# A change to a kernel

A Trainium2 kernel in raw Bass. Each change is traced through the code before it is run; then its result is given, and at the end why.

## The reference

~~~python
import jax, jax.numpy as jnp
from jax import lax
import numpy as np
D_MODEL = 1024
BATCH = 1
SEQ = 512
DEPTH = 2
EXPAND = 2
E_WIDTH = EXPAND * D_MODEL
CONV_W = 3
CHUNK = 128
SG_HEADS = 8
SG_HEAD_DIM = E_WIDTH // SG_HEADS
N_MIXERS = 2
N_A = (DEPTH + 1) // 2
N_B = DEPTH // 2
EPS = 1e-6
kernel_name = "hybrid_shortconv_gmlp_adaln_encoder"
def _rmsnorm(x, g):
    xf = x.astype(jnp.float32)
    y = xf * lax.rsqrt(jnp.mean(xf * xf, axis=-1, keepdims=True) + EPS)
    return (y * g.astype(jnp.float32)).astype(x.dtype)
def _layernorm(x, g, b):
    xf = x.astype(jnp.float32)
    mu = jnp.mean(xf, axis=-1, keepdims=True)
    var = jnp.mean(jnp.square(xf - mu), axis=-1, keepdims=True)
    y = (xf - mu) * lax.rsqrt(var + EPS)
    return (y * g.astype(jnp.float32) + b.astype(jnp.float32)).astype(x.dtype)
def _modulation(c, w_mod, b_mod):
    m = jax.nn.silu(c) @ w_mod + b_mod
    shift, scale, gate = jnp.split(m, 3, axis=-1)
    return shift[:, None, :], scale[:, None, :], gate[:, None, :]
def _short_conv_mixer(h, w_in, w_conv, w_out):
    proj = h @ w_in
    z, bg, cg, xh = jnp.split(proj, 4, axis=-1)
    y = cg * xh
    yp = jnp.pad(y, ((0, 0), (1, 1), (0, 0)))
    y = (yp[:, :-2] * w_conv[:, 0] + yp[:, 1:-1] * w_conv[:, 1]
         + yp[:, 2:] * w_conv[:, 2])
    y = bg * y * jax.nn.silu(z)
    return y @ w_out
def _spatial_gating_mixer(h, w_in, ln_g, ln_b, w_s, b_s, w_out):
    bsz, s, _ = h.shape
    proj = h @ w_in
    z = proj[..., :E_WIDTH]
    uv = jax.nn.gelu(proj[..., E_WIDTH:], approximate=False)
    u, v = jnp.split(uv, 2, axis=-1)
    v = _layernorm(v, ln_g, ln_b)
    vc = v.reshape(bsz, s // CHUNK, CHUNK, SG_HEADS, SG_HEAD_DIM)
    sv = jnp.einsum('gpq,bnqge->bnpge', w_s, vc) + b_s.T[None, None, :, :, None]
    sv = sv.reshape(bsz, s, E_WIDTH)
    y = u * sv * jax.nn.silu(z)
    return y @ w_out
def setup_inputs(seed: int = 0) -> dict:
    key = jax.random.key(seed)
    ks = jax.random.split(key, 16)
    f32 = jnp.float32
    D, E = D_MODEL, E_WIDTH
    x = jax.random.normal(ks[0], (BATCH, SEQ, D), f32)
    c = jax.random.normal(ks[1], (BATCH, D), f32)
    norm_g = 1.0 + 0.05 * jax.random.normal(ks[2], (DEPTH, D), f32)
    w_mod = 0.2 * D ** -0.5 * jax.random.normal(ks[3], (DEPTH, D, 3 * D), f32)
    b_mod = 0.02 * jax.random.normal(ks[4], (DEPTH, 3 * D), f32)
    a_w_in = D ** -0.5 * jax.random.normal(ks[5], (N_A, D, 4 * E), f32)
    a_w_conv = CONV_W ** -0.5 * jax.random.normal(ks[6], (N_A, E, CONV_W), f32)
    a_w_out = E ** -0.5 * jax.random.normal(ks[7], (N_A, E, D), f32)
    b_w_in = D ** -0.5 * jax.random.normal(ks[8], (N_B, D, 3 * E), f32)
    b_ln_g = 1.0 + 0.05 * jax.random.normal(ks[9], (N_B, E), f32)
    b_ln_b = 0.02 * jax.random.normal(ks[10], (N_B, E), f32)
    b_w_s = CHUNK ** -0.5 * jax.random.normal(ks[11], (N_B, SG_HEADS, CHUNK, CHUNK), f32)
    b_b_s = 1.0 + 0.1 * jax.random.normal(ks[12], (N_B, SG_HEADS, CHUNK), f32)
    b_w_out = E ** -0.5 * jax.random.normal(ks[13], (N_B, E, D), f32)
    final_g = 1.0 + 0.05 * jax.random.normal(ks[14], (D,), f32)
    return {"x": x, "c": c, "norm_g": norm_g, "w_mod": w_mod, "b_mod": b_mod,
            "a_w_in": a_w_in, "a_w_conv": a_w_conv, "a_w_out": a_w_out,
            "b_w_in": b_w_in, "b_ln_g": b_ln_g, "b_ln_b": b_ln_b,
            "b_w_s": b_w_s, "b_b_s": b_b_s, "b_w_out": b_w_out,
            "final_g": final_g}
def reference(x, c, norm_g, w_mod, b_mod, a_w_in, a_w_conv, a_w_out,
              b_w_in, b_ln_g, b_ln_b, b_w_s, b_b_s, b_w_out, final_g):
    for i in range(DEPTH):
        shift, scale, gate = _modulation(c, w_mod[i], b_mod[i])
        h = _rmsnorm(x, norm_g[i]) * (1.0 + scale) + shift
        j = i // N_MIXERS
        if i % N_MIXERS == 0:
            y = _short_conv_mixer(h, a_w_in[j], a_w_conv[j], a_w_out[j])
        else:
            y = _spatial_gating_mixer(h, b_w_in[j], b_ln_g[j], b_ln_b[j],
                                      b_w_s[j], b_b_s[j], b_w_out[j])
        x = x + gate * y
    return _rmsnorm(x, final_g)
_drawn_inputs = setup_inputs
def setup_inputs(seed=0):
    import zlib
    import numpy as np
    out = dict(_drawn_inputs(seed))
    spreads = {}
    factors = {'norm_g': 5.288, 'b_mod': 3.064, 'b_ln_g': 45.952, 'b_ln_b': 189.746, 'b_b_s': 23.921}
    for name, (base, spread) in spreads.items():
        noise = np.random.default_rng([zlib.crc32(name.encode()), seed]).standard_normal(out[name].shape)
        drawn = base * np.exp(spread * noise) if base else spread * noise
        out[name] = __import__('jax').numpy.asarray(drawn.astype(out[name].dtype))
    for name, factor in factors.items():
        out[name] = (out[name] * factor).astype(out[name].dtype)
    return out
~~~

## The kernel

This version passes the check below. Parts that the changes do not touch are left out, as marked.

~~~python
from contextlib import ExitStack
import numpy as np
import concourse.bass as bass
from concourse import mybir
F32 = mybir.dt.float32
F32R = mybir.dt.float32r
ACT = mybir.ActivationFunctionType
ALU = mybir.AluOpType
P = 128
D = 1024
S = 512
E = 2048
KD = D // P
KE = E // P
NCH = S // P
HALF = S // 2
EPS = 1e-6
SLOT = 1024
RING = 4
N_RSQRT = 6
# ... lines 21 to 29 stand in the diff
W_AOUT = 8 * PAIRS
W_BV = W_AOUT + 4 * DPAIRS
W_BUZ = W_BV + 16
W_BOUT = W_BUZ + 4 * PAIRS
W_END = W_BOUT + 4 * DPAIRS
Q_END = 4 * DPAIRS + 4 * PAIRS + W_END
Q_MINUS_W = Q_END - W_END
START_ORDER = ["s0", "s0", "s0", "s0", 0, "s1", "s1", 2, "s1", "s1", 1, "s2", "s2", "s2", "s2", 3, "s3", "s3", 5, "s3",
               "s3", 4, "m0", 6, "m1", 7, "m2", "m3", 8, 9, 10]
S_AT = [[q for q, what in enumerate(START_ORDER) if what == f"s{kp}"] for kp in range(4)]
# ... lines 40 to 46 left out
C_BMOD = C_NORM + 2 * KD
C_C = C_BMOD + 6 * KD
C_LNG = C_C + KD
# ... lines 50 to 52 left out
N_COL = C_CONV + 3 * KE
def build(nc, stream, xt, cols_d, wst_d, bs_d, out):
    ctx = ExitStack()
    with ctx:
        def sb(name, shape, dt=F32):
            return ctx.enter_context(nc.sbuf_tensor(name, shape, dt))
        def sem(name):
            return ctx.enter_context(nc.semaphore(name))
        raw = sb("raw", [P, RING, SLOT])
        w_hi = sb("w_hi", [P, RING, SLOT], F32R)
        w_lo = sb("w_lo", [P, RING, SLOT], F32R)
        x = sb("x", [P, KD, S])
        h_hi = sb("h_hi", [P, KD, S], F32R)
# ... lines 66 to 73 stand in the diff
        bs_bc = sb("bs_bc", [P, 8 * P])
        tmp = sb("tmp", [P, 4, S])
        work = sb("work", [P, 2, S])
        ssum = sb("ssum", [P, S])
        term = sb("term", [P, 2, P])
        acc = sb("acc", [P, 2, S])
        cols = sb("cols", [P, N_COL])
        silu_c = sb("silu_c", [P, KD])
        mod = sb("mod", [P, 6 * KD])
        amp = sb("amp", [P, 2 * KD])
        small = sb("small", [P, 8, 4])
        bstat = sb("bstat", [P, NCH, 4, 6])
        mv = sb("mv", [P, NCH, 2])
        ident = sb("ident", [P, P])
        minus_half = sb("minus_half", [P, NCH])
# ... lines 89 to 97 stand in the diff
        blocks = sem("blocks")
        cols_in, x_in, ws_in, bs_in = sem("cols_in"), [sem(f"x_in{k}") for k in range(4)], sem("ws_in"), sem("bs_in")
        consts = sem("consts")
        sc_ready = sem("sc_ready")
        acc_used = sem("acc_used")
# ... lines 103 to 108 stand in the diff
        diag_ready, rstd_bc = sem("diag_ready"), sem("rstd_bc")
        rstd_copied = sem("rstd_copied")
        amp_ready = sem("amp_ready")
        h_scaled = sem("h_scaled")
        h_made, h_hi_cut, h_cut = sem("h_made"), sem("h_hi_cut"), sem("h_cut")
        cg_ready, xh_used, sz_ready, bg_used = sem("cg_ready"), sem("xh_used"), sem("sz_ready"), sem("bg_used")
        y_cut = sem("y_cut")
        x_updated = sem("x_updated")
        v_gelu, v_cut = sem("v_gelu"), sem("v_cut")
        u_gelu = sem("u_gelu")
        vn_cut, sv_done, sv_used = sem("vn_cut"), sem("sv_done"), sem("sv_used")
        z_silu = sem("z_silu")
        out_ready, out_sent = sem("out_ready"), sem("out_sent")
        dve_step = sem("dve_step")
        def q_round(q):
# ... lines 124 to 138 stand in the diff
                sp.dma_start(raw[:, q, :], stream[q, :, :]).then_inc(landed[q], 16)
            with sp.Fori(1, Q_END // RING) as r:
                for j in range(RING):
                    sp.wait_ge(consumed, RING * r + (j - RING + 1))
                    sp.dma_start(raw[:, j, :], stream[RING * r + j, :, :]).then_inc(landed[j], 16)
            for n in range(KD):
                half, k = n // DPAIRS, 2 * (n % DPAIRS)
                sp.wait_ge(out_ready, 2 * n + 2)
                at = slice(HALF * half, HALF * (half + 1))
                sp.dma_start(out[:, k:k + 2, at], x[:, k:k + 2, at]).then_inc(out_sent, 16)
            sp.wait_ge(out_sent, 16 * KD)
        @block.gpsimd
        def _(pool):
            pool.memset(ident[:, :], 0.0).then_inc(consts, 1)
            pool.memset(ones[:, :], 1.0).then_inc(consts, 1)
            pool.wait_ge(consts, 2)
            pool.affine_select(out=ident[:, :], in_=ident[:, :], compare_op=ALU.not_equal, fill=1.0, base=0,
# ... lines 156 to 161 stand in the diff
                if k == 0:
                    pool.wait_ge(rstd_copied, 1)
                    for kp in range(1, DPAIRS + 2):
                        if kp > 1:
                            kt = 2 * kp - 3
                            pool.wait_ge(h_hi_cut, kt + 1)
                            pool.wait_ge(h_cut, kt)
                            pool.tensor_tensor(h_lo[:, kt, :], tmp[:, kt % 4, :], h_hi[:, kt, :].bitcast(F32),
                                               ALU.subtract).then_inc(h_cut, 1)
                        for kt in (2 * kp, 2 * kp + 1):
                            if kt < KD:
                                if kt >= 4:
                                    pool.wait_ge(h_cut, kt - 3)
                                pool.tensor_tensor(tmp[:, kt % 4, :], x[:, kt, :], work[:, 1, :],
                                                   ALU.mult).then_inc(h_scaled, 1)
                if k in (0, 2):
                    pool.wait_ge(stat_sum, k + 1)
                    pool.memset(ssum[:, :], 0.0).then_inc(sq_added, 1)
        @block.scalar
# ... lines 181 to 187 stand in the diff
                    act.wait_ge(blocks, 2 * w - (2 * LEAD - FREE))
                act.activation(w_hi[:, slot[0], :], raw[:, slot[1], :], ACT.Copy).then_inc(hi_cut, 1)
            def cut_hi_start(w):
                q = START_ORDER.index(w)
                cut_hi(w, (w % 4, q % 4), q_round(q), first=w < LEAD)
# ... lines 193 to 195 left out
            def h_pair(layer, done, kp, at):
                h_tiles(layer, done, (2 * kp, 2 * kp + 1), at)
            def h_tiles(layer, done, tiles, at):
                for k in tiles:
                    act.wait_ge(h_scaled, done + k + 1)
                    act.activation(tmp[:, k % 4, at], tmp[:, k % 4, at], ACT.Identity,
                                   scale=amp[:, KD * layer + k:KD * layer + k + 1],
# ... lines 203 to 222 stand in the diff
                    cut_hi_start(0)
                    act.wait_ge(h_scaled, 2)
                    act.activation(work[:, 1, :], p_rstd[:, :], ACT.Copy).then_inc(rstd_copied, 1)
# ... lines 226 to 232 left out
            act.dma_start(rs_bc[:, :], wst_d[:, :]).then_inc(ws_in, 16)
            act.dma_start(bs_bc[:, :], bs_d[:, :]).then_inc(bs_in, 16)
            for u in range(2):
                act.wait_ge(blocks, FREE + 9)
                act.wait_ge(h_cut, KD)
                act.activation(tmp[:, 2 + u, :], pp[u][:, :], ACT.Copy).then_inc(cg_ready, 1)
            cut_hi_start(7)
# ... lines 240 to 246 stand in the diff
                for s in range(8):
                    q = A_Q0 + A_W_AT[s]
                    cut_hi(8 * i + (s + LEAD), ((s + LEAD) % 4, q % 4), 48 * i + q_round(q))
                    if s == 2:
                        act.wait_ge(y_cut, 2 * i + FREE)
                        for u in range(2):
                            act.wait_ge(blocks, 16 * i + (FREE + 2 + u + 1))
                            act.activation(tmp[:, 2 + u, :], pp[u][:, :], ACT.Copy).then_inc(cg_ready, 1)
                    if s == 6:
                        for u in range(2):
                            act.wait_ge(blocks, 16 * i + (FREE + 10 + u + 1))
                            act.activation(tmp[:, u, :], pp[u][:, :], ACT.Silu).then_inc(sz_ready, 1)
            def square_x(layer, j):
                for u in range(2):
                    act.wait_ge(x_updated, 2 * j + (X_STEPS * layer + FREE + u + 2))
                    act.wait_ge(sq_added, 2 * j + (SQ_START + SQ_STEPS * layer + 1))
                    act.activation(tmp[:, 2 + u, :], x[:, bass.ds(2 * j + u, 1), :], ACT.Square).then_inc(sq_ready, 1)
            def square_half(layer, half):
                for u in range(2):
                    act.wait_ge(x_updated, X_STEPS * layer + FREE + 1 + 6 + 2 * half + u + 1)
                    if half == 1:
                        act.wait_ge(stat_sum, 2 * layer + 2)
# ... lines 269 to 275 stand in the diff
                for s in range(4):
                    cut_hi_late(j + W_AOUT // 4, s)
# ... lines 278 to 284 stand in the diff
            cut_hi_late(last, 1)
            cut_hi_late(last, 2)
            h_pair(1, KD, 0, halves[0])
# ... lines 288 to 295 left out
            def v_gelus(c, sts, wait):
                for st in sts:
                    act.wait_ge(*wait(st))
                    act.activation(tmp[:, st, :], v_bank(st)[:, :], ACT.Gelu).then_inc(v_gelu, 1)
# ... lines 300 to 309 left out
            with act.Fori(0, PAIRS) as i:
# ... lines 311 to 318 left out
                for u in range(2):
                    act.wait_ge(blocks, 8 * i + (FREE + 2 * W_BUZ + 6 + u + 1))
                    act.activation(tmp[:, u, :], pp[u][:, :], ACT.Silu).then_inc(z_silu, 1)
# ... lines 322 to 329 left out
        def _(pe):
            for s in free_at_start["pe"]:
                pe.sem_inc(s, FREE)
            def unit(out, stationary, rhs_hi, rhs_lo, kts, first, last):
                for n, kt in enumerate(kts):
                    hi, lo = stationary(n)
                    pe.matmul(out, hi, rhs_hi(kt), start=first and n == 0, stop=False)
                    pe.matmul(out, hi, rhs_lo(kt), start=False, stop=False)
                    mm = pe.matmul(out, lo, rhs_hi(kt), start=False, stop=last and n == len(kts) - 1)
                return mm
            def weights(ring, u, width=256):
# ... lines 341 to 352 stand in the diff
            def half_sums(layer, half):
                pe.wait_ge(sq_added, SQ_START + SQ_STEPS * layer + 1 + 6 + half + 1)
                pe.wait_ge(sq_ready, KD + SQUARES * layer + 6 + 2 * half + 2)
                for st in range(2):
                    at = slice(HALF * half + P * st, HALF * half + P * (st + 1))
                    pe.matmul(p_half[half][:, st:st + 1], ssum[:, at], ones[:, 0:1], start=True, stop=False)
                    mm = pe.matmul(p_half[half][:, st:st + 1], work[:, 1, HALF + P * st:HALF + P * (st + 1)],
                                   ones[:, 0:1], start=False, stop=True)
                mm.then_inc(stat_sum, 1)
            def broadcast(out, n, at):
# ... lines 363 to 396 stand in the diff
                pe.wait_ge(consumed, START_ORDER.index(w) + 1)
                for u in range(2):
# ... lines 399 to 405 stand in the diff
            pe.wait_ge(xh_used, 2)
            for w in (6, 7):
                pe.wait_ge(consumed, START_ORDER.index(w) + 1)
                for u in range(2):
                    unit(pp[2 + u][:, :], weights(w % 4, u), rows(h_hi), rows(h_lo), range(4 * (w - 6), 4 * (w - 5)),
# ... lines 411 to 413 left out
            pe.wait_ge(sz_ready, 2 + FREE)
            with pe.Fori(1, PAIRS) as i:
                for s in range(8):
                    q = A_Q0 - 12 + A_W_AT[s + 8 - LEAD] if s < LEAD else A_Q0 + A_W_AT[s - LEAD]
                    pe.wait_ge(consumed, 12 * i + (q + 1))
                    if s == 0:
                        pe.wait_ge(sz_ready, 2 * i + FREE)
# ... lines 421 to 443 left out
            def last_out_product(layer, w0):
                for half in range(2):
                    for s in range(4):
                        out_slot(layer, w0, DPAIRS - 1, s)
                        for u in range(2):
                            if s == 0 and half == 1:
                                pe.wait_ge(x_updated, X_STEPS * layer + FREE + 6 + u)
                            mm = unit(pp[last_bank(layer, half) + u][:, 0:HALF], weights(s, u), rows(y_hi, halves[half]),
                                      rows(y_lo, halves[half]), range(4 * s, 4 * s + 4), s == 0, s == 3)
                            if half == 1:
                                mm.then_inc(blocks, 1)
                            elif s == 3:
                                mm.then_inc(half_done, 1)
# ... lines 457 to 472 stand in the diff
            def v_tile(st, s, n):
                kt = 2 * s + n
                left_hi, left_lo = (a[:, kt, P * st:P * (st + 1)] for a in (h_hi, h_lo))
                right_hi, right_lo = (a[:, s, S * n:S * (n + 1)] for a in (w_hi, w_lo))
                pe.matmul(v_bank(st)[:, :], left_hi, right_hi, start=kt == 0, stop=False)
                pe.matmul(v_bank(st)[:, :], left_hi, right_lo, start=False, stop=False)
                return pe.matmul(v_bank(st)[:, :], left_lo, right_hi, start=False, stop=kt == KD - 1)
            for half in range(2):
# ... lines 481 to 484 left out
                for s in range(4):
                    pe.wait_ge(consumed, W_BV + s + Q_MINUS_W + 1)
                    for n in range(2):
                        pe.wait_ge(h_cut, KD * (1 + half) + 2 * s + n + 1)
                        for st in (2 * half, 2 * half + 1):
                            mm = v_tile(st, s, n)
                            if half == 1 and n == 1:
                                mm.then_inc(blocks, 1)
                    if half == 0 and s == 1:
# ... lines 494 to 500 stand in the diff
                for s in range(4):
                    pe.wait_ge(consumed, 4 * c + (W_BV + s + Q_MINUS_W + 1))
                    for st in range(NCH):
                        if s == 0:
                            pe.wait_ge(v_gelu, 4 * c + (st - 3))
                        for n in range(2):
                            mm = v_tile(st, s, n)
                        if st % 2:
                            mm.then_inc(blocks, 1)
            pe.wait_ge(v_gelu, 14)
            with pe.Fori(0, PAIRS) as i:
                for s in range(4):
                    pe.wait_ge(consumed, 4 * i + (W_BUZ + s + Q_MINUS_W + 1))
# ... lines 514 to 518 left out
                    if s == 3:
                        pe.wait_ge(sv_used, 2 * i + 2)
                        for u in range(2):
# ... lines 522 to 532 stand in the diff
                             range(4 * (s % 2), 4 * (s % 2) + 4), s % 2 == 0, s % 2 == 1).then_inc(blocks, 1)
            pe.wait_ge(u_gelu, KE + FREE)
            with pe.Fori(0, DPAIRS - 1) as j:
                out_product(1, W_BOUT, j)
            pe.wait_ge(z_silu, KE + FREE)
# ... lines 538 to 544 stand in the diff
                dve.sem_inc(s, FREE)
            dve.sem_inc(x_updated, 1)
            at = [0]
            def step(ins):
                ins.then_inc(dve_step, 1)
                at[0] = at[0] + 1
                return at[0]
            def after(n):
                dve.wait_ge(dve_step, n)
            def loop(start, end, steps, body):
                base = at[0]
                with dve.Fori(start, end) as i:
                    at[0] = i * steps + (base - start * steps)
                    body(i)
                at[0] = base + (end - start) * steps
            def f32(ap):
                return ap.bitcast(F32)
            def cut_lo(n, slot):
                dve.wait_ge(hi_cut, n)
                dve.tensor_tensor(w_lo[:, slot[0], :], raw[:, slot[1], :], f32(w_hi[:, slot[0], :]),
                                  ALU.subtract).then_inc(consumed, 1)
            def cut_lo_start(w):
                cut_lo(CUT_ORDER.index(w) + 1, (w % 4, START_ORDER.index(w) % 4))
# ... lines 568 to 592 stand in the diff
            def mod_slot(rq, land, half, buf, used, wait_acc=None):
                dve.wait_ge(landed[rq], land)
                if wait_acc is not None:
                    dve.wait_ge(acc_used, wait_acc)
                if half:
                    dve.wait_ge(consumed, used)
                for n in range(4):
                    kt = 4 * half + n
                    w = raw[:, rq, 256 * n:256 * (n + 1)]
                    a = acc[:, buf, 0:256]
                    if kt == 0:
                        ins = dve.tensor_scalar(a, w, silu_c[:, kt:kt + 1], None, ALU.mult)
                    else:
                        if n:
                            after(at[0])
                        ins = dve.scalar_tensor_tensor(out=a, in0=w, scalar=silu_c[:, kt:kt + 1], in1=a,
# ... lines 609 to 617 left out
            def rsqrt(k, src, scale, n):
                dve.tensor_scalar(small[:, 0, 0:n], src, scale, EPS, ALU.mult, ALU.add).then_inc(var_ready, 1)
            def diagonals(k, n, first):
                dve.wait_ge(power_ready, k)
                for st in range(n):
                    ins = dve.tensor_scalar(work[:, 0, P * (first + st):P * (first + st + 1)], ident[:, :],
# ... lines 624 to 626 left out
                ins.then_inc(diag_ready, 1)
# ... lines 628 to 630 left out
            def scale_tile(k, rstd, where):
                dve.tensor_tensor(tmp[:, k % 4, where], x[:, k, where], rstd, ALU.mult).then_inc(h_scaled, 1)
            def cut_h_pair(done, kp, where):
                for k in (2 * kp, 2 * kp + 1):
                    cut_h_tile(done, k, where)
            def cut_h_tile(done, k, where):
# ... lines 637 to 657 stand in the diff
                if kp:
                    cut_lo_start((0, 1, 3, 4)[kp])
                dve.wait_ge(acc_used, kp + 1)
                k = 2 * kp
                n = step(dve.scalar_tensor_tensor(out=amp[:, k:k + 2], in0=p_small[:, 4 * kp:4 * kp + 2], scalar=1.0,
                                                  in1=cols[:, C_BMOD + KD + k:C_BMOD + KD + k + 2],
                                                  op0=ALU.add, op1=ALU.add))
# ... lines 665 to 667 left out
                dve.tensor_tensor(amp[:, k:k + 2], amp[:, k:k + 2], cols[:, C_NORM + k:C_NORM + k + 2],
                                  ALU.mult).then_inc(amp_ready, 1)
# ... lines 670 to 673 left out
                cut_h_tile(0, 2 * kp, ALL)
                if kp < 3:
                    start_tiles(kp + 1, 2, 3)
# ... lines 677 to 683 stand in the diff
                    mod_slot(q % 4, q_round(q), k % 2, k // 2, q, 4 if k % 2 == 0 else None)
                else:
                    q = A_Q0 + A_MOD_AT[k]
                    mod_slot(q % 4, 48 * i + q_round(q), k % 2, k // 2, 12 * i + q,
                             2 * i + (3 + k // 2) if k % 2 == 0 else None)
            def convolve(i, u, n, t):
                w = cols[:, bass.ds(2 * i + (C_CONV + KE * t + u), 1)]
# ... lines 691 to 760 left out
            def update_x(layer, j):
                for u in range(2):
# ... lines 763 to 765 left out
                    dve.scalar_tensor_tensor(out=xa, in0=pp[2 * layer + u][:, :], scalar=gate(layer, 2 * j + u), in1=xa,
                                             op0=ALU.mult, op1=ALU.add).then_inc(x_updated, 1)
                for u in range(2):
                    add_squares(layer, 2 * j + (u + 1), 2 * j + (u + 1), tmp[:, 2 + u, :], ALL)
            def update_half(layer, half):
                w = (W_AOUT, W_BOUT)[layer]
                for u in range(2):
# ... lines 773 to 777 left out
                    dve.scalar_tensor_tensor(out=xa, in0=pp[last_bank(layer, half) + u][:, 0:HALF],
                                             scalar=gate(layer, 6 + u), in1=xa,
                                             op0=ALU.mult, op1=ALU.add).then_inc(x_updated, 1)
                    if u == 0 and layer == 1:
                        add_half(layer, half)
            def add_half(layer, half):
                add_squares(layer, 6 + 2 * half + 1, 6 + half + 1, work[:, 1, 0:HALF], halves[half])
            def start_rstd(k, half):
# ... lines 786 to 792 stand in the diff
                in1=cols[:, C_NORM + KD:C_NORM + 2 * KD], op0=ALU.add, op1=ALU.mult)
            with dve.Fori(0, DPAIRS - 1) as j:
                for s in range(4):
# ... lines 796 to 866 left out
            def layer_b_uz(i):
# ... lines 868 to 883 left out
                for st in range(NCH):
                    after(k[st])
                    dve.scalar_tensor_tensor(out=vn_lo[:, :, P * st:P * (st + 1)], in0=vt[:, :, st, :],
                                             scalar=ln_rstd[:, st:st + 1],
                                             in1=f32(vn_hi[:, :, P * st:P * (st + 1)]),
                                             op0=ALU.mult, op1=ALU.subtract).then_inc(vn_cut, 1)
                n = []
                for u in range(2):
                    n.append(step(dve.scalar_tensor_tensor(
                        out=term[:, u, :], in0=rs_bc[:, bass.ds(P * i, P)],
                        scalar=cols[:, bass.ds(2 * i + (C_LNB + u), 1)], in1=bs_bc[:, bass.ds(P * i, P)],
# ... lines 895 to 907 stand in the diff
                    dve.wait_ge(sv_used, 2 * i + (2 + u + 1))
                    dve.wait_ge(u_gelu, 2 * i + (FREE + u + 1))
                    n.append(step(dve.tensor_tensor(work[:, u, :], work[:, u, :], tmp[:, 2 + u, :], ALU.mult)))
                cut_lo_late(i + W_BUZ // 4, 3)
                for u in range(2):
                    after(n[u])
# ... lines 914 to 920 stand in the diff
                    cut_lo_late(j + W_BOUT // 4, s)
                update_x(1, j)
            cut_lo_late(W_BOUT // 4 + DPAIRS - 1, 0)
            for half in range(2):
# ... lines 925 to 928 left out
                for k in range(KD):
                    xa = x[:, k, halves[half]]
                    dve.scalar_tensor_tensor(out=xa, in0=xa, scalar=cols[:, C_FG + k:C_FG + k + 1],
                                             in1=p_half[half][:, 0:HALF], op0=ALU.mult,
                                             op1=ALU.mult).then_inc(out_ready, 1)
def _slot(w, row, col, n_tiles, width):
    part = w[row:row + n_tiles * P, col:col + width].reshape(n_tiles, P, width)
    return part.transpose(1, 0, 2).reshape(P, n_tiles * width)
def _stream(w_mod, a_in, a_out, b_in, b_out):
# ... lines 938 to 941 left out
        for col in (2 * E, 3 * E, 0, E):
# ... lines 943 to 948 left out
        for col in (E, 0):
# ... lines 950 to 955 left out
    def start_slot(kp, j):
        parts = [_slot(w_mod[0], 256 * j, col + 256 * kp, 2, 256).reshape(P, 2, 256) for col in (D, 0)]
        return np.concatenate(parts, axis=2).reshape(P, SLOT)
# ... lines 959 to 972 left out
def kernel(x, c, norm_g, w_mod, b_mod, a_w_in, a_w_conv, a_w_out, b_w_in, b_ln_g, b_ln_b, b_w_s, b_b_s, b_w_out,
# ... lines 974 to 979 left out
    rows = [a["norm_g"], a["b_mod"], a["c"], a["b_ln_g"], a["b_ln_b"], a["final_g"], a["a_w_conv"][0].T]
# ... lines 981 to 993 left out
~~~

## The check

Each version is built for the chip and then run in the instruction-level simulator with its race detector on. The run must end, and the outputs must be finite and agree with the reference within bounds. A version can fail by a data race, a semaphore race, a deadlock, NaN or inf, wrong values, a read of memory that it has not written, or a refusal by the build. The simulator fills memory that was never written with NaN and refuses most reads of bytes that still belong to an earlier tile. The race detector takes semaphore waits and drains, with what follows from them, as order. Queue order serves between TensorE's matmuls and transposes, except in the row-tile case below; on another engine it does not order a compute instruction's write after an earlier compute instruction's read, whatever the distance. It also counts as data races, when nothing orders them, two engines on one PSUM bank and 32-partition quadrant, reads included; two matmuls from different row tiles of one tiling mode into one bank and quadrant; and two Pool instructions in which different Q7 cores both read or both write the same 16 partitions, the cores being counted from each operand's start partition. A wait on an engine's compute instruction covers its earlier compute instructions. Most reads of SBUF or PSUM bytes last written under another tensor's name are refused, padding included.

## Change 1, to the kernel above

~~~diff
--- before.py
+++ after.py
@@ -21,9 +21,10 @@
 X_STEPS = KD + 2 + 1
 SQUARES = KD + 2
 SQ_STEPS = 1 + 6 + 2
-SQ_START = KD - 1
+SQ_START = 5
+DIRECT = ((3, 5), (5,), (5,), (5,))
 FREE = 2
-WARM = (16, 14, 8)
+WARM = (15, 0, 8)
 LEAD = 3
 PAIRS = KE // 2
 DPAIRS = KD // 2
@@ -66,8 +67,7 @@
         h_lo = sb("h_lo", [P, KD, S], F32R)
         y_hi = sb("y_hi", [P, KE, S], F32R)
         y_lo = sb("y_lo", [P, KE, S], F32R)
-        ws_hi = sb("ws_hi", [P, 8 * P], F32R)
-        ws_lo = sb("ws_lo", [P, 8 * P], F32R)
+        ws = sb("ws", [P, 8, 2, P], F32R)
         vn_hi = sb("vn_hi", [P, 2, S], F32R)
         vn_lo = sb("vn_lo", [P, 2, S], F32R)
         rs_bc = sb("rs_bc", [P, 8 * P])
@@ -89,9 +89,9 @@
         ones = sb("ones", [P, P])
         ones_r = sb("ones_r", [P, P], F32R)
         pp = [ctx.enter_context(nc.psum_tensor(f"pp{b}", [P, S], F32)) for b in range(4)]
-        p_small = ctx.enter_context(nc.psum_tensor("p_small", [P, S], F32))
-        p_rstd = ctx.enter_context(nc.psum_tensor("p_rstd", [P, S], F32))
-        p_sv = [ctx.enter_context(nc.psum_tensor(f"p_sv{u}", [P, S], F32)) for u in range(2)]
+        p_aux = ctx.enter_context(nc.psum_tensor("p_aux", [P, 4, S], F32))
+        p_small, p_rstd = p_aux[:, 0, :], p_aux[:, 1, :]
+        p_pair = [p_aux[:, 2 + u, :] for u in range(2)]
         landed = [sem(f"landed{j}") for j in range(RING)]
         consumed = sem("consumed")
         hi_cut = sem("hi_cut")
@@ -103,6 +103,8 @@
         ws_hi_cut, ws_cut = sem("ws_hi_cut"), sem("ws_cut")
         rs_summed = sem("rs_summed")
         sq_ready = sem("sq_ready")
+        sq_odd = sem("sq_odd")
+        direct_done = sem("direct_done")
         sq_added = sem("sq_added")
         stat_sum, var_ready, power_ready = sem("stat_sum"), sem("var_ready"), sem("power_ready")
         half_done = sem("half_done")
@@ -124,15 +126,18 @@
             return 16 * (q // RING + 1)
         ALL = slice(0, S)
         halves = [slice(0, HALF), slice(HALF, S)]
+        def x_squared(k):
+            return tmp[:, k, :] if k < 4 else (rs_bc, bs_bc)[k // 2 - 2][:, S * (k % 2):S * (k % 2 + 1)]
         def last_bank(layer, half):
             return 2 * ((layer + 1 + half) % 2)
         def v_bank(st):
             return pp[(st + 2) % 4]
-        p_half = [p_rstd, p_sv[0]]
+        p_half = [p_rstd, p_pair[0]]
         free_at_start = {"act": [sz_ready, u_gelu, z_silu], "pe": [sv_done, blocks], "dve": [bg_used, y_cut, x_updated, v_cut]}
         block = ctx.enter_context(nc.Block())
         @block.sync
         def _(sp):
+            sp.dma_start(cols[:, :], cols_d[:, :]).then_inc(cols_in, 16)
             for k in range(4):
                 sp.dma_start(x[:, 2 * k:2 * k + 2, :], xt[:, 2 * k:2 * k + 2, :]).then_inc(x_in[k], 16)
             for q in range(RING):
@@ -156,6 +161,12 @@
                                pattern=[[-1, P]], channel_multiplier=1).then_inc(consts, 1)
             pool.memset(minus_half[:, :], -0.5).then_inc(consts, 1)
             pool.wait_ge(consts, 4)
+            for n, k in enumerate((3, 5)):
+                pool.wait_ge(sq_ready, k + 1)
+                if n:
+                    pool.wait_ge(sq_odd, n)
+                pool.tensor_tensor(work[:, 0, :], work[:, 0, :] if n else x_squared(1), x_squared(k),
+                                   ALU.add).then_inc(sq_odd, 1)
             for k in range(N_RSQRT):
                 pool.wait_ge(var_ready, k + 1)
                 pool.tensor_tensor(small[:, 2, :], small[:, 0, :], minus_half[:, :], ALU.pow).then_inc(power_ready, 1)
@@ -181,7 +192,6 @@
         def _(act):
             for s in free_at_start["act"]:
                 act.sem_inc(s, FREE)
-            act.dma_start(cols[:, :], cols_d[:, :]).then_inc(cols_in, 16)
             def cut_hi(w, slot, land, first=False):
                 act.wait_ge(landed[slot[1]], land)
                 if not first:
@@ -203,20 +213,17 @@
                                    bias=mod[:, 3 * KD * layer + k:3 * KD * layer + k + 1]).then_inc(h_made, 1)
                     act.wait_ge(h_made, done + k + 1)
                     act.activation(h_hi[:, k, at], tmp[:, k % 4, at], ACT.Copy).then_inc(h_hi_cut, 1)
+            act.wait_ge(cols_in, 16)
+            act.activation(silu_c[:, :], cols[:, C_C:C_C + KD], ACT.Silu).then_inc(sc_ready, 1)
             for k in range(KD):
                 act.wait_ge(x_in[k // 2], 16)
-                if k >= 4:
-                    act.wait_ge(sq_added, 1 + k % 2)
-                act.activation(tmp[:, k % 4, :], x[:, k, :], ACT.Square).then_inc(sq_ready, 1)
-                if k == 1:
-                    act.wait_ge(cols_in, 16)
-                    act.activation(silu_c[:, :], cols[:, C_C:C_C + KD], ACT.Silu).then_inc(sc_ready, 1)
+                act.activation(x_squared(k), x[:, k, :], ACT.Square).then_inc(sq_ready, 1)
             for kp, before, after in ((0, [0], [2]), (1, [1], []), (2, [3], [5]), (3, [4], [6])):
                 if kp == 0:
                     act.wait_ge(consts, 3)
                     act.wait_ge(power_ready, 1)
                     act.wait_ge(sq_added, SQ_START)
-                    for st in range(NCH):
+                    for st in range(2):
                         ins = act.activation(work[:, 0, P * st:P * (st + 1)], ident[:, :], ACT.Copy,
                                              scale=small[:, 2, st:st + 1])
                     ins.then_inc(diag_ready, 1)
@@ -240,7 +247,7 @@
             cut_hi_start(8)
             for u in range(2):
                 act.wait_ge(blocks, FREE + 10 + u + 1)
-                act.activation(tmp[:, u, :], p_sv[u][:, :], ACT.Silu).then_inc(sz_ready, 1)
+                act.activation(tmp[:, u, :], p_pair[u][:, :], ACT.Silu).then_inc(sz_ready, 1)
             cut_hi_start(9)
             cut_hi_start(10)
             with act.Fori(1, PAIRS) as i:
@@ -269,7 +276,8 @@
                     act.activation(work[:, 1, HALF * u:HALF * (u + 1)], x[:, 6 + u, halves[half]],
                                    ACT.Square).then_inc(sq_ready, 1)
             act.wait_ge(ws_in, 16)
-            act.activation(ws_hi[:, :], rs_bc[:, :], ACT.Copy).then_inc(ws_hi_cut, 1)
+            act.activation(ws[:, :, 0, :], rs_bc[:, :].rearrange("q (h p) -> q h p", p=P),
+                           ACT.Copy).then_inc(ws_hi_cut, 1)
             act.wait_ge(consts, 3)
             act.activation(ones_r[:, :], ones[:, :], ACT.Copy).then_inc(ws_hi_cut, 1)
             with act.Fori(0, DPAIRS - 1) as j:
@@ -278,7 +286,7 @@
                 square_x(0, j)
             act.wait_ge(rs_summed, 1)
             for n in range(2):
-                act.activation(rs_bc[:, n * S:(n + 1) * S], p_sv[n][:, :], ACT.Copy).then_inc(sv_used, 1)
+                act.activation(rs_bc[:, n * S:(n + 1) * S], p_pair[n][:, :], ACT.Copy).then_inc(sv_used, 1)
             last = W_AOUT // 4 + DPAIRS - 1
             cut_hi_late(last, 0)
             square_half(0, 0)
@@ -341,12 +349,12 @@
                 return lambda n: tuple(a[:, ring, width * n + P * u:width * n + P * (u + 1)] for a in (w_hi, w_lo))
             def rows(a, at=ALL):
                 return lambda kt: a[:, kt, at]
-            def mod_columns(pairs, used):
+            def mod_columns(pairs, used, begun=False):
                 pe.wait_ge(consumed, used)
                 for col, parts in pairs:
                     for n, part in enumerate(parts):
-                        mm = pe.matmul(p_small[:, col:col + 1], part, ones[:, 0:1], start=n == 0,
-                                       stop=n == len(parts) - 1)
+                        mm = pe.matmul(p_small[:, col:col + 1], part, ones[:, 0:1], start=n == 0 and not begun,
+                                       stop=n == len(parts) - 1, skip_group_check=begun)
                 mm.then_inc(acc_used, 1)
             def group_columns(n, used):
                 mod_columns([(2 * n + t, [acc[:, n, P * t:P * (t + 1)]]) for t in range(2)], used)
@@ -363,34 +371,59 @@
                 pe.wait_ge(diag_ready, n)
                 pe.matmul(out, ones[:, :], work[:, 0, at], start=True, stop=True).then_inc(rstd_bc, 1)
             def start_columns(kp):
-                mod_columns([(4 * kp + t, [acc[:, kp % 2, P * t:P * (t + 1)]]) for t in range(4)], S_AT[kp][3] + 1)
+                mod_columns([(4 * kp + t, [acc[:, kp % 2, P * t:P * (t + 1)]]) for t in range(4)], S_AT[kp][3] + 1,
+                            begun=True)
+            def direct_columns(kp):
+                for n, kt in enumerate(DIRECT[kp]):
+                    q = S_AT[kp][kt // 2]
+                    pe.wait_ge(landed[q % 4], q_round(q))
+                    for t in range(4):
+                        at = S * (kt % 2) + P * t
+                        mm = pe.matmul(p_small[:, 4 * kp + t:4 * kp + t + 1], raw[:, q % 4, at:at + P],
+                                       silu_c[:, kt:kt + 1], start=n == 0, stop=False, skip_group_check=True)
+                    mm.then_inc(direct_done, 1)
             def keep_clock(n):
                 for _ in range(n):
                     pe.matmul(pp[3][:, 0:P], ones[:, :], ones[:, :], start=True, stop=True)
             pe.wait_ge(consts, 3)
-            pe.wait_ge(sq_ready, 2)
+            pe.wait_ge(sq_ready, 3)
             keep_clock(WARM[0])
             pe.wait_ge(sq_added, SQ_START)
             for st in range(NCH):
                 mm = pe.matmul(p_rstd[:, st:st + 1], ssum[:, P * st:P * (st + 1)], ones[:, 0:1], start=True, stop=True)
             mm.then_inc(stat_sum, 1)
+            pe.wait_ge(sc_ready, 1)
+            direct_columns(0)
             keep_clock(WARM[1])
-            broadcast(p_rstd[:, :], 1, ALL)
+            broadcast(p_rstd[:, :], 2, ALL)
             start_columns(0)
             keep_clock(WARM[2])
             for kp in range(4):
                 w = (0, 1, 3, 4)[kp]
                 pe.wait_ge(consumed, START_ORDER.index(w) + 1)
+                def part(b, u, n, stationary, moving, start, stop):
+                    at = slice(S * n + P * (2 * b + u), S * n + P * (2 * b + u + 1))
+                    return pe.matmul(pp[2 * b + u][:, :], stationary[:, w % 4, at], moving[:, 2 * kp + n, :],
+                                     start=start, stop=stop)
                 for n in range(2):
                     k = 2 * kp + n
+                    if k == 0:
+                        pe.wait_ge(h_hi_cut, 1)
+                        for s in (w_hi, w_lo):
+                            for b in range(2):
+                                for u in range(2):
+                                    part(b, u, n, s, h_hi, s is w_hi, False)
                     pe.wait_ge(h_cut, k + 1)
                     for b in range(2):
                         for u in range(2):
-                            at = slice(S * n + P * (2 * b + u), S * n + P * (2 * b + u + 1))
-                            mm = unit(pp[2 * b + u][:, :], lambda _: (w_hi[:, w % 4, at], w_lo[:, w % 4, at]),
-                                      rows(h_hi), rows(h_lo), (k,), k == 0, k == KD - 1)
+                            if k:
+                                part(b, u, n, w_hi, h_hi, False, False)
+                                part(b, u, n, w_lo, h_hi, False, False)
+                            mm = part(b, u, n, w_hi, h_lo, False, k == KD - 1)
                         if n == 1:
                             mm.then_inc(blocks, 1)
+                if kp < 3:
+                    direct_columns(kp + 1)
                 if kp < 3:
                     start_columns(kp + 1)
                 w = (2, 5)[kp // 2]
@@ -399,7 +432,7 @@
                     for n in range(2):
                         k = 2 * kp + n
                         at = slice(256 * (k % 4) + P * u, 256 * (k % 4) + P * (u + 1))
-                        mm = unit(p_sv[u][:, :], lambda _: (w_hi[:, w % 4, at], w_lo[:, w % 4, at]),
+                        mm = unit(p_pair[u][:, :], lambda _: (w_hi[:, w % 4, at], w_lo[:, w % 4, at]),
                                   rows(h_hi), rows(h_lo), (k,), k == 0, k == KD - 1)
                     if kp % 2:
                         mm.then_inc(blocks, 1)
@@ -457,16 +490,16 @@
                             if half == 1 and s == 0 and u == 1:
                                 half_sums(layer, 0)
                             if half == 1 and s == 1 and u == 1:
-                                broadcast(p_half[0][:, 0:HALF], 2 * layer + 2, slice(0, HALF))
+                                broadcast(p_half[0][:, 0:HALF], 2 * layer + 3, slice(0, HALF))
             pe.wait_ge(sz_ready, KE + FREE)
             with pe.Fori(0, DPAIRS - 1) as j:
                 out_product(0, W_AOUT, j)
             pe.wait_ge(ws_cut, 1)
             pe.wait_ge(ws_hi_cut, 2)
             for n in range(2):
-                at = slice(n * S, (n + 1) * S)
-                pe.matmul(p_sv[n][:, :], ones_r[:, :], ws_hi[:, at], start=True, stop=False)
-                mm = pe.matmul(p_sv[n][:, :], ones_r[:, :], ws_lo[:, at], start=False, stop=True)
+                for part in range(2):
+                    mm = pe.matmul(p_pair[n].rearrange("q (h p) -> q h p", p=P), ones_r[:, :],
+                                   ws[:, 4 * n:4 * n + 4, part, :], start=part == 0, stop=part == 1)
             mm.then_inc(rs_summed, 1)
             pe.wait_ge(bg_used, KE + FREE)
             last_out_product(0, W_AOUT)
@@ -494,7 +527,7 @@
                         pe.wait_ge(sv_used, 2)
                         half_sums(0, 1)
                     if half == 0 and s == 2:
-                        broadcast(p_half[1][:, 0:HALF], 3, slice(HALF, S))
+                        broadcast(p_half[1][:, 0:HALF], 4, slice(HALF, S))
                 if half == 0:
                     mm.then_inc(half_done, 2)
             with pe.Fori(1, 4) as c:
@@ -522,11 +555,13 @@
                             for n in range(NCH):
                                 pe.wait_ge(vn_cut, 4 * i + (n + 1))
                                 at = slice(P * n, P * (n + 1))
-                                right_hi, right_lo = (a[:, bass.ds(P * i, P)] for a in (ws_hi, ws_lo))
-                                o = p_sv[u][:, at]
-                                pe.matmul(o, vn_hi[:, u, at], right_hi, start=True, stop=False)
-                                pe.matmul(o, vn_hi[:, u, at], right_lo, start=False, stop=False)
-                                mm = pe.matmul(o, vn_lo[:, u, at], right_hi, start=False, stop=True)
+                                o = p_aux[:, 2 * u + n // 2, 256 * (n % 2):256 * (n % 2 + 1)]
+                                pe.matmul(o.rearrange("p (a e) -> p a e", a=2), vn_hi[:, u, at],
+                                          ws[:, bass.ds(i, 1), :, :].rearrange("q h a p -> q (h a) p"),
+                                          start=True, stop=False)
+                                mm = pe.matmul(o[:, 0:P], vn_lo[:, u, at],
+                                               ws[:, bass.ds(i, 1), 0, :].rearrange("q h p -> q (h p)"),
+                                               start=False, stop=True)
                             mm.then_inc(sv_done, 1)
                     for u in range(2):
                         unit(pp[2 * (1 - s // 2) + u][:, :], weights(s, u), rows(h_hi), rows(h_lo),
@@ -538,7 +573,7 @@
             pe.wait_ge(sv_used, 2 + KE)
             last_out_product(1, W_BOUT)
             half_sums(1, 1)
-            broadcast(p_half[1][:, 0:HALF], 5, slice(HALF, S))
+            broadcast(p_half[1][:, 0:HALF], 6, slice(HALF, S))
         @block.vector
         def _(dve):
             for s in free_at_start["dve"]:
@@ -568,25 +603,26 @@
             def cut_lo_late(n, s):
                 w = s + LEAD
                 cut_lo(4 * n + (w + 1), (w % 4, w % 4))
-            start_at = [0]
+            start_at = [None, 0]
             def start_tile(kp, kt):
                 q, n = S_AT[kp][kt // 2], kt % 2
                 a, w = acc[:, kp % 2, :], raw[:, q % 4, S * n:S * (n + 1)]
                 if n == 0:
                     dve.wait_ge(landed[q % 4], q_round(q))
-                    if kt:
-                        dve.wait_ge(consumed, S_AT[kp][kt // 2 - 1] + 1)
-                else:
-                    after(start_at[0])
-                if kt == 0:
-                    ins = dve.tensor_scalar(a, w, silu_c[:, kt:kt + 1], None, ALU.mult)
-                else:
+                if kt:
+                    dve.wait_ge(*start_at)
                     ins = dve.scalar_tensor_tensor(out=a, in0=w, scalar=silu_c[:, kt:kt + 1], in1=a,
                                                    op0=ALU.mult, op1=ALU.add)
+                else:
+                    ins = dve.tensor_scalar(a, w, silu_c[:, kt:kt + 1], None, ALU.mult)
                 if n == 0:
-                    start_at[0] = step(ins)
+                    start_at[:] = dve_step, step(ins)
                 else:
                     ins.then_inc(consumed, 1)
+                    start_at[:] = consumed, q + 1
+            def release(kp, n):
+                dve.wait_ge(direct_done, sum(len(DIRECT[k]) for k in range(kp)) + n + 1)
+                dve.sem_inc(consumed, 1)
             def start_tiles(kp, *kts):
                 for kt in kts:
                     start_tile(kp, kt)
@@ -637,21 +673,30 @@
                 dve.wait_ge(h_hi_cut, done + k + 1)
                 dve.tensor_tensor(h_lo[:, k, where], tmp[:, k % 4, where], f32(h_hi[:, k, where]),
                                   ALU.subtract).then_inc(h_cut, 1)
-            sums = (ssum[:, :], work[:, 0, :])
-            for k in range(2, KD):
+            for n, k in enumerate((2, 4, 6, 7)):
                 dve.wait_ge(sq_ready, k + 1)
-                if k >= 4:
-                    dve.wait_ge(sq_added, k - 3)
-                dve.tensor_tensor(sums[k % 2], sums[k % 2] if k >= 4 else tmp[:, k % 2, :], tmp[:, k % 4, :],
+                if n:
+                    dve.wait_ge(sq_added, n)
+                dve.tensor_tensor(ssum[:, :], ssum[:, :] if n else x_squared(0), x_squared(k),
                                   ALU.add).then_inc(sq_added, 1)
             dve.wait_ge(sc_ready, 1)
             start_tiles(0, 0)
-            dve.wait_ge(sq_added, KD - 2)
+            dve.wait_ge(sq_odd, 2)
+            dve.wait_ge(sq_added, 4)
             dve.tensor_tensor(ssum[:, :], ssum[:, :], work[:, 0, :], ALU.add).then_inc(sq_added, 1)
-            start_tiles(0, 1, 2)
+            start_tiles(0, 1)
             dve.wait_ge(stat_sum, 1)
             rsqrt(1, p_rstd[:, 0:NCH], 1.0 / D, NCH)
-            start_tiles(0, 3, 4, 5, 6, 7)
+            start_tiles(0, 2, 4)
+            dve.wait_ge(power_ready, 1)
+            for st in range(2, 4):
+                ins = dve.tensor_scalar(work[:, 0, P * st:P * (st + 1)], ident[:, :], small[:, 2, st:st + 1], None,
+                                        ALU.mult)
+            ins.then_inc(diag_ready, 1)
+            start_tiles(0, 6)
+            release(0, 0)
+            release(0, 1)
+            start_tiles(0, 7)
             dve.wait_ge(rstd_bc, 1)
             scale_pair(0, 0, p_rstd[:, :], ALL)
             for kp in range(4):
@@ -677,7 +722,9 @@
                 if kp % 2 == 0:
                     cut_lo_start((2, 5)[kp // 2])
                 if kp < 3:
-                    start_tiles(kp + 1, 4, 5, 6, 7)
+                    start_tiles(kp + 1, 4, 6)
+                    release(kp + 1, 0)
+                    start_tiles(kp + 1, 7)
             def group_slot(i, k):
                 if isinstance(i, int):
                     q = START_ORDER.index(f"m{k}")
@@ -786,7 +833,8 @@
                 dve.wait_ge(stat_sum, k if k < 4 else k - 1)
                 rsqrt(k, p_half[half][:, 0:2], 1.0 / D, 2)
             dve.wait_ge(ws_hi_cut, 1)
-            dve.tensor_tensor(ws_lo[:, :], rs_bc[:, :], f32(ws_hi[:, :]), ALU.subtract).then_inc(ws_cut, 1)
+            dve.tensor_tensor(ws[:, :, 1, :], rs_bc[:, :].rearrange("q (h p) -> q h p", p=P), f32(ws[:, :, 0, :]),
+                              ALU.subtract).then_inc(ws_cut, 1)
             after(at[0])
             dve.scalar_tensor_tensor(
                 out=amp[:, KD:2 * KD], in0=mod[:, 4 * KD:5 * KD], scalar=1.0,
@@ -895,13 +943,18 @@
                         op0=ALU.mult, op1=ALU.add)))
                 cut_lo_late(i + W_BUZ // 4, 2)
                 dve.wait_ge(vn_cut, 4 * i + 4)
+                mixed = [p_aux[:, 2 * u:2 * u + 2, :].rearrange("p b (n a e) -> p (b n) a e", a=2, e=P) for u in range(2)]
+                gain = [cols[:, bass.ds(2 * i + (C_LNG + u), 1)] for u in range(2)]
+                out = [work[:, u, :].rearrange("p (b e) -> p b e", e=P) for u in range(2)]
                 for u in range(2):
                     dve.wait_ge(sv_done, 2 * i + (FREE + u + 1))
                     after(n[u])
                     tb = term[:, u, :].unsqueeze(1).broadcast_to([P, NCH, P])
-                    dve.scalar_tensor_tensor(out=work[:, u, :].rearrange("p (b e) -> p b e", e=P),
-                                             in0=p_sv[u][:, :].rearrange("p (b e) -> p b e", e=P),
-                                             scalar=cols[:, bass.ds(2 * i + (C_LNG + u), 1)], in1=tb,
+                    n[u] = step(dve.scalar_tensor_tensor(out=out[u], in0=mixed[u][:, :, 0, :], scalar=gain[u], in1=tb,
+                                                         op0=ALU.mult, op1=ALU.add))
+                for u in range(2):
+                    after(n[u])
+                    dve.scalar_tensor_tensor(out=out[u], in0=mixed[u][:, :, 1, :], scalar=gain[u], in1=out[u],
                                              op0=ALU.mult, op1=ALU.add).then_inc(sv_used, 1)
                 n = []
                 for u in range(2):
@@ -914,7 +967,7 @@
                     dve.wait_ge(z_silu, 2 * i + (FREE + u + 1))
                     n[u] = step(dve.tensor_tensor(work[:, u, :], work[:, u, :], tmp[:, u, :], ALU.mult))
                 cut_y(i, dve_step, n[0] - 1)
-            loop(0, PAIRS, 4 + 4 + 2 + 2 + 2 + 2, layer_b_uz)
+            loop(0, PAIRS, 4 + 4 + 2 + 2 + 2 + 2 + 2, layer_b_uz)
             dve.sem_inc(x_updated, 1)
             with dve.Fori(0, DPAIRS - 1) as j:
                 for s in range(4):
~~~

### Trace

1. Hunks in order.
- Constants: `SQ_START = 5`, new `DIRECT`, `WARM`.
- `ws` [P,8,2,P] replaces `ws_hi`/`ws_lo`. `p_aux` (4 banks) covers `p_small`, `p_rstd` and `p_pair`. New semaphores are `sq_odd` and `direct_done`. `x_squared` places squares 4 to 7 in `rs_bc`/`bs_bc`.
- The `cols` DMA moves to SP. Pool sums squares 1, 3, 5 into `work[:,0]`.
- ACT does silu first, squares without waits, and diagonals 0 and 1 only. It also fills `ws` part 0 and copies `p_pair`.
- PE: `mod_columns(begun)`, `direct_columns`, split products in the start loop, renumbered broadcasts, `ws` row sums, and spatial products 256 wide.
- DVE: the `start_tile` chain, `release`, a new square sum, diagonals 2 and 3, the `ws` low part, the two-pass `mixed` read, and two more steps per trip.

2. Squares. ACT increments `sq_ready` 8 times. Pool adds squares 1+3, then +5, with `sq_odd` 1 as order. DVE adds 0+2, +4, +6, +7, giving `sq_added` 1 to 4. Then, after `dve.wait_ge(sq_odd, 2)` and `sq_added` 4, it adds `work[:,0]`, giving 5 = `SQ_START`. All eight tiles are summed once. The later DMA into `rs_bc` follows ACT's `act.wait_ge(sq_added, SQ_START)`, so the parked squares have been read by then.

3. Diagonals. ACT writes columns 0 to 255 of `work[:,0]` after `sq_added` 5. DVE writes 256 to 511 after `power_ready` 1, which follows `stat_sum` and therefore the same final add. Two increments make `broadcast(p_rstd, 2, ALL)` right, and the later counts 3, 4, 5, 6 each rise by one.

4. Can `release` free a raw slot too early? For kp=0 the slots are q=0..3, and the direct tiles are kt 3 (q1) and kt 5 (q2). DVE tile 1 makes `consumed` 1, then tiles 2, 4, 6 run, each waiting on `dve_step` of the tile before. By the time `release(0, 0)` and `release(0, 1)` issue, tiles 2 and 4 are complete because tile 6 waited on tile 4. Both also wait for `direct_done` 1 and 2. `consumed` becomes 3, and tile 7 makes it 4. For kp=1 (q=5,6,8,9), tile 3 gives 7, the weight cut at q7 gives 8, `release` gives 9 and tile 7 gives 10. Tile 6 waits for tile 4's step, which covers that earlier cut. For kp=3 (q=16,17,19,20), the release of q19 waits for `direct_done` 5. The counts agree with the slot order.

5. Is there a cycle through `direct_done`? PE's `direct_columns(0)` needs `stat_sum` work already issued, `sc_ready`, and first-round `landed`. None of these waits on the releases. For kp=1 PE needs `h_cut` 2 and `landed[0]` at 48, whose refill needs `consumed` 5. DVE reaches that with the first weight cut, before `release(1, 0)`. No cycle appears in the printed lines.

6. Does `direct_columns(kp+1)` write the `p_small` bank while DVE reads it? PE has passed `pe.wait_ge(h_cut, k + 1)` for k = 2kp+1. Tile k needs ACT's use of `amp`, which follows DVE's `amp_ready` and so its read of `p_small[:, 4kp:...]`. Lines 665 to 667 are left out, but they sit before that increment on the same engine, so its completion covers them. The banks are not in conflict there.

7. Accumulation in `p_small`. The direct product issues, per kt, four columns with `start=n == 0, stop=False`. All four columns 4kp..4kp+3 share one 2 KiB bank and all four quadrants. The Trainium skill's PSUM page states that a `first_mm` matmul clears the written bits of the whole bank in the quadrants written, not just its own columns, and that a later matmul without it overwrites where the bit is clear.

For kp=0, kt=3:
- t=0, start: all bits cleared, bit 0 set.
- t=1, start: bit 0 cleared, bit 1 set.
- t=2, start: only bit 2 remains.
- t=3, start: only bit 3 remains.

For kt=5, start is False. Columns 0, 1, 2 have clear bits, so each is overwritten and its kt=3 product is lost. Column 3 adds.
Then `start_columns(0)` with `begun=True` has start False everywhere. Bits 0..3 are set, so it adds. Columns 0 to 2 hold everything except kt=3.

8. Middle and last trips. For kp=1, `DIRECT` is `(5,)`, so n=0 only and every matmul has start True. At the end only bit 7 is set. `start_columns(1)` then writes columns 4, 5, 6 with start False onto clear bits and overwrites kt=5's product, while column 7 adds. kp=2 loses it in columns 8, 9, 10, and kp=3 in 12, 13, 14.
Is the missing tile supplied elsewhere? DVE's lists are 0, 1, 2, 4, 6, 7 for kp=0 and skip only 5 later, so `acc` never holds the lost part. The removed behaviour computed all eight tiles in `acc`, and each column closed with one matmul, so cleared bits did not matter then. `skip_group_check=True` switches off a check and sets no bits.

9. Size of the loss. One of eight 128-row blocks of `silu(c) @ w_mod[0]` vanishes from three of every four column groups. A modulation entry is about 0.2 times the rms of silu(c), near 0.1. The lost block is about a third of that, a few hundredths against `1 + scale`. The amplitude `norm_g` times that error passes into layer A's h. The values are finite, since every column is still written. The kernel carries hi/lo splits for near-fp32 accuracy, so an error of percents in h should exceed the bounds.

10. Remaining places. In the start loop, k=0 opens each `pp` bank once with `s is w_hi`, and `h_lo` closes at k=7. Each bank has one group.
The `ws` row sums give 4×128 = 512 columns, one bank per n.
The spatial product starts on 256 columns, and its lo part immediately adds on `o[:, 0:P]`, whose bits are freshly set. The next n's start clears only finished groups.
DVE reads `mixed` halves in two passes, so each instruction has one PSUM tensor. Adding the second half times `gain` gives the sum.
u=0 now uses banks 0 and 1 of `p_aux`. PE waits `sv_used` 2i+2 before reuse, which the second pass of the previous trip supplies.
Two added steps match `4 + 4 + 2 + 2 + 2 + 2 + 2`.

11. Weighing. Ordering, slot release and bank sharing close on printed waits. The `p_small` fault depends on no timing: TensorE writes land in issue order, so the lost products are certain on every schedule. The forecast is finite but wrong outputs from the bank-wide clear in `direct_columns`.

Verdict before the run: it gives wrong values (chance of passing: 6 in 100).

### Result

The version gave wrong values.

~~~text
output 0 (1, 512, 1024): relative error 1.345e-01 (under 2e-2 is asked for); farthest at (0, 0, 982): 2.3860621452331543 for 0.6918578147888184
~~~

## Trying a fix

Steps 7 and 8 found it: in `direct_columns`, `start=n == 0` clears the bank's bits at every `t`. That accounts for finite output at relative error 1.345e-01 against 2e-2. Only the first column of each `kp` may start; the other three then overwrite clear bits.

~~~diff
--- before.py
+++ after.py
@@ -381,5 +381,5 @@
                         at = S * (kt % 2) + P * t
                         mm = pe.matmul(p_small[:, 4 * kp + t:4 * kp + t + 1], raw[:, q % 4, at:at + P],
-                                       silu_c[:, kt:kt + 1], start=n == 0, stop=False, skip_group_check=True)
+                                       silu_c[:, kt:kt + 1], start=n == 0 and t == 0, stop=False, skip_group_check=True)
                     mm.then_inc(direct_done, 1)
             def keep_clock(n):
~~~

One start per `kp` clears the bank; columns 1 to 3 then overwrite, and `kt` 5 and `start_columns` add to all four. Earlier columns lose only their bits, since `start_columns(kp)` finished them before `direct_columns(kp + 1)`. No count or wait changes. The risk is a second numerical fault hidden by the first, in the spatial products or a left-out line; the printed layouts agree, so a pass is likely. Chance of passing: 90 in 100.

The patched version passed the check.

The pass confirms that the lone start flag was at fault; the patched version was not run on a chip. The patch cures it, adds no order and keeps the whole change. One forecast clause is false: "`kt` 5 and `start_columns` add to all four" holds for `kp` 0 only. For `kp` 1 to 3, `kt` 5 is the opening product, and only `start_columns` adds to all four columns.

## Why change 1 failed

The deciding rule is from the Trainium skill's PSUM page: a `first_mm` matmul clears the written bits, not the data, of the whole bank in the quadrants it writes. Before the change each `p_small` column was closed by its one matmul, so cleared bits cost nothing. The page's bit behaviour was measured on trn2, so a chip would give wrong sums silently; not run there.

The trace in hindsight. The forecast was right. Four details are false, none deciding. Step 4 has tiles 2, 4 and 6 each waiting on `dve_step`, but for `kp` 0 tile 2 waits on `consumed` 1, which `start_at` holds after tile 1. Step 1 says that ACT squares without waits, but only the `sq_added` wait is gone and `act.wait_ge(x_in[k // 2], 16)` stays. Step 9's "three of every four column groups" holds for the shift and scale columns only, since `start_slot` takes `col in (D, 0)`; the gate columns of `w_mod[0]` have no direct product. Step 7 decided it, by following the bits through the starts at `t` 0 to 3; step 8 extended it to the one-tile lists. Recounted: `direct_done` 5 for the last release, `landed[0]` at 48 and `consumed` 5 for the refill all hold. The result bears out step 9's estimate that the loss exceeds the bound. Step 6 leaned on left-out lines between the `p_small` read and `amp_ready`, and on an `amp_ready` wait that is not printed, so step 11 is wrong that bank sharing closes on printed waits. The patched version, which differs only in the start flag, settles the doubts closed in steps 4, 5, 6 and 10, for the simulator only.

To carry over. When single-matmul PSUM columns become groups that stay open across several matmuls in one bank, follow the written bits through every `start`: only the first matmul issued in that bank and quadrant may carry it while the others are open.
